# A change to a kernel

A Trainium2 kernel in Tile. Each change is traced through the code before it is run; then its result is given, and at the end why.

## The inputs

From the reference program:

~~~python
D_MODEL = 1024
BATCH = 1
SEQ = 256
DEPTH = 1
GRID_W = 64
CTX_LEN = 256
N_MIXERS = 2
N_CONV_LAYERS = (DEPTH + N_MIXERS - 1) // N_MIXERS
N_DELTA_LAYERS = DEPTH // N_MIXERS
CONV_WIDTH = 31
DN_HEADS = 8
DN_HEAD_DIM = D_MODEL // DN_HEADS
DN_SHORT_CONV = 5
DN_CHUNK = 64
N_DIRS = 2
DN_QKV = 3 * D_MODEL
DN_IN = 4 * D_MODEL + 2 * N_DIRS * DN_HEADS
FFN_HIDDEN = 4 * D_MODEL
EPS = 1e-6
DEPTH_2 = 2
BLOCK_Q = 128
MLA_HEADS = 6
MLA_Q_LORA = 384
MLA_KV_LORA = 256
MLA_NOPE = 64
MLA_ROPE = 32
MLA_V = 64
ROPE_THETA = 10000.0
DSA_HEADS = 5
DSA_DIM = 64
IDX_HEADS = 8
IDX_DIM = 64
DSA_TOPK = 256
SB_HEADS = 5
SB_DIM = 64
REL_BUCKETS = 32
REL_MAX_DIST = 128
D_FF = -(-8 * D_MODEL // (3 * 256)) * 256
PLE_DIM = 256
MIX_WIDTH = MLA_HEADS * MLA_V + DSA_HEADS * DSA_DIM + SB_HEADS * SB_DIM
D_IN = sum(IN_SPLITS)
_drawn_inputs = setup_inputs
def setup_inputs(seed=0):
    out = dict(first_inputs(seed))
    for name, value in second_inputs(seed + 1).items():
        if name != "x":
            out[name + "_2"] = value
    return out
def setup_inputs(seed=0):
    import zlib
    import numpy as np
    out = dict(_drawn_inputs(seed))
    spreads = {}
    factors = {'norm1_g': 5.307,
     'norm2_g': 3.363,
     'conv_b_pw1': 5.529,
     'conv_b_dw': 3.539,
     'conv_ln_g': 4.745,
     'conv_ln_b': 5.328,
     'conv_b_pw2': 4.036,
     'mla_q_norm_2': 7.229,
     'mla_kv_norm_2': 3.897,
     'ple_norm_2': 4.545}
    for name, (base, spread) in spreads.items():
        noise = np.random.default_rng([zlib.crc32(name.encode()), seed]).standard_normal(out[name].shape)
        drawn = base * np.exp(spread * noise) if base else spread * noise
        out[name] = __import__('jax').numpy.asarray(drawn.astype(out[name].dtype))
    for name, factor in factors.items():
        out[name] = (out[name] * factor).astype(out[name].dtype)
    return out
~~~

## The kernel

This version passes the check below. Parts that the changes do not touch are left out, as marked.

~~~python
import math
from contextlib import ExitStack
import numpy as np
import concourse.bass as bass
import concourse.tile as tile
from concourse import mybir
from concourse._compat import with_exitstack
F32 = mybir.dt.float32
F32R = mybir.dt.float32r
AF = mybir.ActivationFunctionType
ALU = mybir.AluOpType
P = 128
T = 256
D = 1024
KB = D // P
TAPS = 31
SEG = 64
NSEG = T // SEG
CIRC = SEG + TAPS // 2
NFREQ = (CIRC - 1) // 2
RANK = 1 + 3 * NFREQ
NHID = 4096 // P
NFF = 2816 // P
BIG = NFF * 512
ALL_K = list(range(KB))
PW2_EARLY, PW2_LATE = [0, 1, 2, 3], [4, 5, 6, 7]
WO_EARLY, WO_LATE = [6, 7, 3, 4], [5, 0, 1, 2]
EPS = 1e-6
# ... lines 29 to 37 stand in the diff
        plan.append((("mod",) + key, 2048, False))
    def mats(name, layer, n):
        for i in range(n):
            plan.append(((name, layer, i), 1024, True))
# ... lines 42 to 65 stand in the diff
        mats("w2", half, 16)
    for l in range(LAYERS):
        for i in range(4):
            plan.append((("v", l, i), 2 * VW, True))
        mats("in", l, 18)
        for name, n in (("ukv", 2), ("uq", 3)):
            for i in range(n):
                plan.append(((name, l, i), 768, True))
        for i in range(1 if l == 0 else 0, 2):
            plan.append((("pp", l, i), 1024, True))
        mats("wo", l, 8)
        mats("gu", l, 44)
        mats("dn", l, 22)
        mats("pg", l, 8)
    return plan
def _groups(plan):
    groups, i = [], 0
    while i < len(plan):
        n = 1
        if plan[i][2] and i + 1 < len(plan) and plan[i + 1][2] and plan[i][1] + plan[i + 1][1] <= 2048:
            n = 2
        groups.append(list(range(i, i + n)))
        i += n
    return groups
# ... lines 90 to 95 stand in the diff
_OFF = np.concatenate([[0], np.cumsum([384, 256, 32, 320, 64, 64, 512, 64, 8, 320, 320, 320])])
CQ, CKV, KR, DQ, DK, DV, IQ, IK, IW, SQ, SK, SV = [int(o) for o in _OFF[:-1]]
def _r(start, n):
    return list(range(start, start + n))
def _in_tiles():
# ... lines 101 to 112 left out
def _uq_cols():
    cols = []
    for h in range(6):
        b = 96 * h
        cols += _r(b, 96) + _r(b + 80, 16) + _r(b + 64, 16)
    return cols
# ... lines 119 to 127 left out
def _mixed(w, early, late):
    m = w.shape[1] // P
    b = w.reshape(w.shape[0] // P, P, m, P)
    first = b[early].transpose(1, 0, 2, 3).reshape(P, -1)
    then = b[late].transpose(1, 2, 0, 3).reshape(P, -1)
    return np.concatenate([first, then], axis=1)
def _flat_stream(a):
    parts = {}
    def cut(name, l, arr, width):
# ... lines 137 to 145 stand in the diff
            parts[("mod", "pair", piece, k)] = wm[:, k, piece * D : (piece + 2) * D]
    pw1 = a["conv_w_pw1"][0].reshape(KB, P, 2, 4, 256)
    halves = [pw1[k, :, :, q].reshape(P, 512) for q, k in PW1]
    cut("pw1", 0, np.concatenate(halves, axis=1), 1024)
    cut("pw2", 0, _mixed(a["conv_w_pw2"][0], PW2_EARLY, PW2_LATE), 1024)
    for half in range(2):
        w1 = a["mlp_w1"][0][:, half * 2048 : (half + 1) * 2048]
        if half == 0:
            w1 = np.concatenate([_mixed(w1[:, :D], ALL_K, []), _tiled(w1[:, D:])], axis=1)
        else:
            w1 = _tiled(w1)
        cut("w1", half, w1, 1024)
        cut("w2", half, _tiled(a["mlp_w2"][0][half * 2048 : (half + 1) * 2048]), 1024)
    for l in range(LAYERS):
# ... lines 160 to 164 left out
        both = np.concatenate([_tiled(ukv[:, UK_COLS]), _rows(ukv[:, UV_COLS]).reshape(P, -1)], axis=1)
# ... lines 166 to 168 left out
        gu = np.stack([_tiled(a["w_gate_2"][l]).reshape(P, NFF, 1024), _tiled(a["w_up_2"][l]).reshape(P, NFF, 1024)], axis=2)
        cut("gu", l, gu.reshape(P, -1), 1024)
        cut("dn", l, _tiled(a["w_down_2"][l]), 1024)
# ... lines 172 to 189 left out
def _vectors(a):
    def cols(v):
# ... lines 192 to 195 left out
    got = {
        "c": cols(a["c"]), "b_mod": cols(a["b_mod"]), "norm1_g": cols(a["norm1_g"]),
        "norm2_g": cols(a["norm2_g"]), "final_g": cols(a["final_g"]),
        "ln_g": cols(a["conv_ln_g"]), "ln_b": cols(a["conv_ln_b"]),
        "b_pw2": cols(a["conv_b_pw2"]), "attn_norm": cols(a["attn_norm_2"]), "ffn_norm": cols(a["ffn_norm_2"]),
        "ple_norm": cols(a["ple_norm_2"]), "final_norm": cols(a["final_norm_2"]),
        "q_norm": cols(a["mla_q_norm_2"]), "kv_norm": cols(a["mla_kv_norm_2"]), "rel": rel,
    }
    out = np.concatenate([got[n] for n in VEC], axis=1)
    return np.ascontiguousarray(out, dtype=np.float32)
# ... lines 206 to 208 left out
def _transforms():
    f = np.arange(1, NFREQ + 1)[None, :]
    turn = lambda n: 2 * np.pi * np.mod(n[:, None] * f, CIRC) / CIRC
    n = np.arange(SEG)
    j = TAPS // 2 - np.arange(TAPS)
    re_w, im_w = np.cos(turn(j)), -np.sin(turn(j))
    re_u, im_u = np.cos(turn(n)), -np.sin(turn(n))
    at = np.concatenate([np.ones((TAPS, 1)), re_w + im_w, re_w, im_w], axis=1)
    bt = np.concatenate([np.ones((SEG, 1)), re_u, im_u - re_u, re_u + im_u], axis=1)
    cos, sin = np.cos(turn(n)), np.sin(turn(n))
    ct = np.concatenate([np.ones((SEG, 1)), 2 * (cos - sin), -2 * sin, -2 * cos], axis=1).T / CIRC
    return at, bt, ct
# ... lines 221 to 227 stand in the diff
        pos += n
    return off, pos
CON, NCON = _const_layout()
CON_FIRST = CON["ident"][0]
def _constants():
    i = np.arange(P)
    row, col = i[:, None], i[None, :]
    ident = (row == col).astype(np.float32)
    ones = np.ones((P, P), np.float32)
    ntri = -(row >= col).astype(np.float32)
    strict = (row < col).astype(np.float32)
    sneg = np.where(row < col, 0.0, NEG)
    diag = np.where(col <= row, 0.0, NEG)
    cmask = np.concatenate([diag, np.zeros((P, P)), diag], axis=1)
    half = 16
    inv = np.float32(10000.0) ** (-np.arange(half, dtype=np.float32) / np.float32(half))
# ... lines 244 to 247 left out
    df = np.maximum(d, 1).astype(np.float32)
    large = 16 + (np.log(df / np.float32(16)) / np.float32(math.log(8.0)) * np.float32(16)).astype(np.int32)
    bucket = np.where(d < 16, d, np.minimum(large, 31))
    hot = (row == bucket[None, :]).astype(np.float32)
    at, bt, ct = (np.zeros((P, n)) for n in (RANK, RANK, SEG))
# ... lines 253 to 263 stand in the diff
LOOK = 2
RAWS = 3
class Weights:
    def __init__(self, nc, raw_pool, split_pool, stream, homes):
        self.nc, self.raw_pool, self.split_pool, self.stream = nc, raw_pool, split_pool, stream
# ... lines 269 to 271 left out
        for idx in GROUPS:
            self.goff.append(off)
            off += P * sum(PLAN[i][1] for i in idx)
        self.parts = {}
        self.half = {}
        self.left = {}
# ... lines 278 to 285 stand in the diff
            idx = GROUPS[g]
            w = sum(PLAN[j][1] for j in idx)
            if PLAN[idx[0]][2]:
                if not self.raw_free:
                    return
# ... lines 291 to 293 left out
            else:
                if not self.homes:
                    return
                t = self.home_of[idx[0]] = self.homes.pop(0)
# ... lines 298 to 300 left out
            for j in idx:
                self.parts[j] = t[:, pos : pos + PLAN[j][1]]
                pos += PLAN[j][1]
            self.next_group += 1
    def hi(self, upto):
        while self.next_split <= min(upto, len(PLAN) - 1):
            i = self.next_split
            if PLAN[i][2]:
                raw = self.parts.pop(i)
                hi = self.split_pool.tile([P, 1024], F32R, tag="hi", name=f"hi{i}")
                self.nc.scalar.copy(hi[:, : PLAN[i][1]], raw)
                if _pool_lo(PLAN[i][0]):
                    self._lo(i, raw, hi, self.nc.gpsimd)
                else:
                    self.half[i] = (raw, hi)
            self.next_split += 1
# ... lines 317 to 321 left out
    def _lo(self, i, raw, hi, eng):
        w = PLAN[i][1]
        lo = self.split_pool.tile([P, 1024], F32R, tag="lo", name=f"lo{i}")
        eng.tensor_sub(lo[:, :w], raw, hi[:, :w])
        self.parts[i] = (hi, lo)
# ... lines 327 to 331 left out
    def _look(self, i):
        n = LOOK
        while n and i + 1 < len(PLAN):
            i += 1
            n -= PLAN[i][2]
        return i
    def ahead(self, hi=False):
        if self.paused:
            return
        if hi:
            self.hi(self._look(self.at - 1))
        self.rest(self._look(self.at - 1))
    def get(self, key, hold=False):
        i = self.at
        assert PLAN[i][0] == key, (PLAN[i][0], key)
        if (self.paused or hold) and PLAN[i][2]:
            assert i in self.parts
# ... lines 349 to 356 stand in the diff
@with_exitstack
def tile_conformer_then_mixer(ctx: ExitStack, tc: tile.TileContext, stream, xT, pT, vec, con, rows_in, taps, out):
    nc = tc.nc
    ctx.enter_context(tc.manual_schedule())
    cp = ctx.enter_context(tc.tile_pool(name="cp", bufs=1))
    rawp = ctx.enter_context(tc.tile_pool(name="rawp", bufs=RAWS))
    spp = ctx.enter_context(tc.tile_pool(name="spp", bufs=LOOK + 1))
    xsp = ctx.enter_context(tc.tile_pool(name="xsp", bufs=2))
    tp = ctx.enter_context(tc.tile_pool(name="tp", bufs=2))
    big = ctx.enter_context(tc.tile_pool(name="big", bufs=1))
    dram = ctx.enter_context(tc.tile_pool(name="dram", bufs=1, space=bass.MemoryType.DRAM))
    pp_ = ctx.enter_context(tc.tile_pool(name="pp_", bufs=8, space=bass.MemoryType.PSUM))
    def bank(name):
        return pp_.tile([P, 512], F32, tag="b", name=name)
    vecs = cp.tile([P, NVEC], F32, name="vecs")
# ... lines 372 to 378 stand in the diff
        cp.tile([P, 2048], F32, tag="pp", name="home0"), xsp.tile([P, 2048], F32, tag="cx", name="home1", bufs=1),
    ]
    pair = xsp.tile([P, 2, 2048], F32, tag="xs", name="home2")
    homes += [pair[:, 0, :], pair[:, 1, :]]
    W = Weights(nc, rawp, spp, stream, homes)
    W.pump()
    def V(name, i=0, n=None):
        off, cnt = VEC[name]
        return vecs[:, off + i : off + i + (n if n is not None else cnt - i)]
    def C(name):
        off, cnt = CON[name]
        return cons[:, off : off + cnt]
# ... lines 391 to 396 stand in the diff
            try:
                next(g)
            except StopIteration:
                gens.remove(g)
# ... lines 401 to 404 left out
    def slot():
        step(stages)
        step(bg)
    def drain():
        while bg:
            slot()
    def ln_exp():
        nc.scalar.preload_act_table_set("natural_log_exp_and_others")
# ... lines 413 to 416 left out
    def split(xs, k, src):
        nc.scalar.copy(xs[:, k, :T], src)
        nc.vector.tensor_sub(xs[:, k, T:], src, xs[:, k, :T])
# ... lines 420 to 422 left out
    class Lag:
# ... lines 424 to 428 left out
        def flush(self):
# ... lines 430 to 432 left out
    def square(src):
        s = tp.tile([P, T], F32, tag="sq", name="sq", bufs=2)
        nc.scalar.activation(s, src, AF.Square)
        return s
    def square_add(acc, src, first, scale=1.0):
# ... lines 438 to 443 left out
    def square_of(m, acc, parts, alone=1):
        if m < KB - alone:
            square_add(acc, h[:, m, :], m == 0)
            parts[:] = [acc]
        else:
            parts.append(square(h[:, m, :]))
    def col_sum(*parts):
        ps = bank("cs_ps")
        for i, part in enumerate(parts):
            nc.tensor.matmul(ps[:, :T], ones, part, start=(i == 0), stop=(i == len(parts) - 1))
        return ps[:, :T]
    def tok_sum(*parts):
        ps = bank("ts_ps")
        for t in range(2):
            for i, part in enumerate(parts):
                nc.tensor.matmul(
                    ps[:, t : t + 1], part[:, t * P : (t + 1) * P], ones[:, 0:1],
                    start=(i == 0), stop=(i == len(parts) - 1),
                )
        return ps[:, :2]
    def mm3(ps, hi, lo, xs, k, first, last):
# ... lines 465 to 475 stand in the diff
            hi, lo = W.get((name, l, i0 + i))
# ... lines 477 to 486 stand in the diff
                    state["m"] += 1
                    state["k"] = 0
                if b == 3:
                    slot()
                    for d in due:
                        take(evac(*d))
                elif i == n_chunks - 1 and b in steps:
                    W.ahead()
                    step(stages)
            if i == n_chunks - 1:
                for d in done:
                    take(evac(*d))
                while stages and flush:
                    step(stages)
            else:
                W.ahead()
            slot()
            if after is not None:
                after(i)
    class Mixed:
        def __init__(self, name, l, xs, early, late, evac):
            self.name, self.l, self.xs, self.early, self.late, self.evac = name, l, xs, early, late, evac
# ... lines 509 to 512 left out
        def _mm(self, hi, lo, b, m, k, first, last):
            ps, s, xs = self.out(m), slice(b * P, (b + 1) * P), self.xs
            kw = dict(skip_group_check=True)
            nc.tensor.matmul(ps, hi[:, s], xs[:, k, :T], start=first and m < 4, stop=False, **kw)
            nc.tensor.matmul(ps, lo[:, s], xs[:, k, :T], start=False, stop=False, **kw)
            nc.tensor.matmul(ps, hi[:, s], xs[:, k, T:], start=False, stop=last, **kw)
        def step(self):
            if self.banks is None:
                self.banks = [bank("mx_ps") for _ in range(4)]
            hi, lo = W.get((self.name, self.l, self.i))
            k = self.early[self.i]
            last = self.i == len(self.early) - 1 and not self.late
            for m in range(8):
                self._mm(hi, lo, m, m, k, self.i == 0, last)
                if m == 3 and not W.paused:
                    slot()
            W.ahead()
            self.i += 1
        def finish(self, hold=False):
            nl, b = len(self.late), 0
            for m in range(8):
                for j, k in enumerate(self.late):
                    if b % 8 == 0:
                        hi, lo = W.get((self.name, self.l, self.i), hold=hold and b == 8 * nl - 8)
                        self.i += 1
                    self._mm(hi, lo, b % 8, m, k, False, j == nl - 1)
                    b += 1
                self.evac(m, self.out(m))
# ... lines 541 to 562 stand in the diff
        row = tp.tile([P, 512], F32, tag="modrow", name="modrow", bufs=1)
# ... lines 564 to 595 stand in the diff
        ps = bank("wf_ps")
        nc.tensor.matmul(ps[:RANK], C("at")[:TAPS], rows1[:TAPS, 512 * c : 512 * c + 512], start=True, stop=True)
        nc.vector.tensor_copy(wf[:RANK, 512 * c : 512 * c + 512], ps[:RANK])
# ... lines 599 to 639 stand in the diff
                bg.append(conv(t, c0, 256 * q + 256))
    stats = tp.tile([P, 2, 3, 6], F32, tag="lnstats", name="lnstats", bufs=1)
    def conv(t, c0, c1):
        n = c1 - c0
        xp = [bank("x_ps") for _ in range(2)]
        for s in range(2):
            r = slice(SEG * s, SEG * s + SEG)
            nc.tensor.matmul(xp[s][:RANK, :n], C("bt")[r], u[r, t, c0:c1], start=True, stop=True)
        yield
        for s in range(2):
            nc.vector.tensor_mul(prods[:RANK, 2 * t + s, c0:c1], xp[s][:RANK, :n], wf[:RANK, c0:c1])
        yield
        o = bank("c_ps")
        for s in range(2):
            nc.tensor.matmul(
                o[SEG * s : SEG * s + SEG, :n], C("ct")[: RANK + 1], prods[: RANK + 1, 2 * t + s, c0:c1],
                start=True, stop=True,
# ... lines 657 to 663 stand in the diff
            q, k = PW1[2 * i + j]
            if k == 0 and q not in gated:
                pw1_bias(q)
            s = slice(512 * j, 512 * j + 512)
            for t in range(2):
                xh, xl = (xs[:, k, T * part + P * t : T * part + P * t + P] for part in range(2))
                kw = dict(start=False, skip_group_check=True)
                nc.tensor.matmul(gated[q][t], xh, hi[:, s], stop=False, **kw)
                nc.tensor.matmul(gated[q][t], xh, lo[:, s], stop=False, **kw)
                nc.tensor.matmul(gated[q][t], xl, hi[:, s], stop=(k == KB - 1), **kw)
            if k == KB - 1:
                bg.append(glu(q))
# ... lines 676 to 704 stand in the diff
    rs = tp.tile([P, 384], F32, tag="t384", name="relrow", bufs=5)
    def bias_rows():
        ps = bank("rel_ps")
        nc.tensor.matmul(ps[:5, :384], V("rel")[:32], C("hot")[:32], start=True, stop=True)
        yield
        nc.scalar.copy(rs[:5], ps[:5, :384])
    def bias_tiles():
        nc.gpsimd.dma_start(rows, rs[:5])
        for hh in range(5):
            nc.gpsimd.dma_start(skew[hh, :P], rows[hh : hh + 1].to_broadcast([P, 384]))
        for hh in range(5):
            flat = skew[hh].rearrange("p c -> (p c)")
            for c0, base, n in ((0, 255, 128), (128, 127, 256)):
                src = flat[base : base + P * 383].rearrange("(p c) -> p c", c=383)[:, :n]
                nc.gpsimd.dma_start(biasr[:, hh, c0 : c0 + n], src)
            yield
    mv_ = tp.tile([P, 2, 2], F32, tag="lnmv", name="lnmv", bufs=1)
    rstd = tp.tile([P, 2], F32, tag="rt", name="rstd")
    for t in range(2):
        nc.vector.bn_aggr(mv_[:, t, :], stats[:, t].rearrange("p a b -> p (a b)"))
    rsqrt_(rstd, mv_[:, :, 1], 1.0)
    nc.scalar.preload_act_table_set("silu_and_others")
    for c in range(2):
        for t in range(2):
            part = cb[:, t, 512 * c : 512 * c + 512]
            nc.vector.tensor_scalar(part, part, mv_[:, t, 0:1], rstd[:, t : t + 1], ALU.subtract, ALU.mult)
    G2 = cp.tile([P, KB], F32, name="G2")
    gb = cp.tile([P, KB], F32, name="gb")
    nc.vector.tensor_mul(gb, mods[:, 2, :], V("b_pw2"))
    for b in range(KB):
        nc.gpsimd.tensor_scalar(h[:, b, :], h[:, b, :], gb[:, b : b + 1], None, ALU.add)
    xs = xsp.tile([P, KB, 512], F32R, tag="xs", name="xs_ln")
    accA = tp.tile([P, T], F32, tag="accA", name="accA")
    hg = bigf[:, 2048 : 2048 + KB * T].rearrange("p (k t) -> p k t", k=KB)
    parts = []
    def ev_pw2(m, ps):
        nc.vector.scalar_tensor_tensor(h[:, m, :], ps, mods[:, 2, m : m + 1], h[:, m, :], ALU.mult, ALU.add)
        square_of(m, accA, parts, 2)
        if m < KB - 2 and m % 2:
            nc.scalar.activation(hg[:, m, :], h[:, m, :], AF.Copy, scale=G2[:, m : m + 1])
# ... lines 745 to 773 stand in the diff
    ln_exp()
    pw2.finish()
    rbc = tp.tile([P, T], F32, tag="rbc", name="rbc")
    ps = col_sum(*parts)
    px = xsp.tile([P, 5, 512], F32R, tag="cx", name="px", bufs=1)
    for k in range(2):
        split(px, k, pTs0[:, k, :])
    W.hi(W.at + 2)
    rsqrt_(rbc, ps, 1.0 / D)
    xs = xsp.tile([P, KB, 512], F32R, tag="xs", name="xs_h2")
    pp0 = cp.tile([P, KB, T], F32, tag="pp", name="pp")
    hi, lo = W.get(("pp", 0, 0))
    pp_ps = [bank("pp_ps") for _ in range(2)]
    for m in range(4):
        for k in range(2):
            s = slice((2 * m + k) * P, (2 * m + k + 1) * P)
            mm3(pp_ps[m // 2][:, (m % 2) * T : (m % 2) * T + T], hi[:, s], lo[:, s], px, k, k == 0, k == 1)
    act_of = {}
    squares = {}
    def w1_square(m, ps):
        a = squares[m] = tp.tile([P, T], F32, tag="t256", name="actv", bufs=6)
        nc.scalar.activation(a, ps, AF.Relu)
        nc.vector.tensor_mul(a, a, a)
    def w1_split(m):
# ... lines 798 to 805 stand in the diff
        nc.vector.tensor_sub(act_of["act"][:, m, T:], a, act_of["act"][:, m, :T])
    xh2 = xs
    w1a = Mixed("w1", 0, xh2, ALL_K, [], None)
    first = W.at
    W.rest(first)
    def h2_scale(k):
        nc.vector.tensor_mul(hg[:, k, :], hg[:, k, :], rbc)
    h2_scale(0)
    h2_scale(1)
    W.paused = True
    for k in range(KB + 1):
        if k < KB:
            nc.scalar.activation(xh2[:, k, :T], hg[:, k, :], AF.Identity, bias=mods[:, 3, k : k + 1])
        if 0 < k and k + 1 < KB:
            h2_scale(k + 1)
        if k > 0:
            nc.vector.scalar_tensor_tensor(
                xh2[:, k - 1, T:], hg[:, k - 1, :], mods[:, 3, k - 1 : k], xh2[:, k - 1, :T], ALU.add, ALU.subtract
            )
            if k == KB:
                bigt = big.tile([P, BIG], F32R, tag="big", name="big1")
                act = act_of["act"] = bigt[:, : 16 * 512].rearrange("p (k t) -> p k t", k=16)
            w1a.step()
        if k == 1:
            W.rest(first + 1)
        if k in (2, 4):
            nc.vector.tensor_copy(pp0[:, k - 2 : k, :].rearrange("p k t -> p (k t)"), pp_ps[k // 2 - 1])
        if k > 1:
            slot()
            W.hi(first + k)
            W.rest(first + k)
    W.paused = False
    drain()
    W.ahead(hi=True)
    def early_tiles():
        order = [0, 4, 1, 5, 2, 6, 3, 7]
        for i in range(KB + 1):
            if i < KB:
                w1_square(order[i], w1a.out(order[i]))
            if i > 0:
# ... lines 846 to 869 stand in the diff
        bigf = big.tile([P, BIG], F32, tag="big", name=f"big_a{l}")
        pos = [0]
        def carve(n):
            s = slice(pos[0], pos[0] + n)
            pos[0] += n
            assert pos[0] <= BIG
            return bigf[:, s]
# ... lines 877 to 886 left out
        mix = xsp.tile([P, KB, 512], F32R, tag="xs", name=f"mix{l}")
        rr = tp.tile([P, T], F32, tag="rbc", name="rr")
        rt = tp.tile([P, 2], F32, tag="rt", name="rt")
        r1 = None if accB is None else tp.tile([P, T], F32, tag="r1", name="r1", bufs=1)
        def token_scales():
            if accB is None:
# ... lines 893 to 924 left out
        for i in range(4):
            hi, lo = W.get(("v", l, i))
# ... lines 927 to 954 left out
            t = tp.tile([P, T], F32, tag="t256", name="cfull", bufs=6)
# ... lines 956 to 1051 left out
        def value_out(g, vt, pT_):
# ... lines 1053 to 1056 left out
            pair = sorted([half[g // 2], (g, vt, pT_)], key=lambda one: one[0])
# ... lines 1058 to 1068 left out
        half = {}
# ... lines 1070 to 1102 left out
        def stick_head(g, qh, kh, vt):
# ... lines 1104 to 1114 left out
            nc.vector.tensor_mul(diagonal(sp), diagonal(sp), C("strict")[:, None, :].to_broadcast([P, 2, P]))
            yield
            yield
            kw = dict(start=False, stop=True, skip_group_check=True)
            nc.tensor.matmul(ps[:, 0:256], C("ntri"), sp[:, 0:256], **kw)
            nc.tensor.matmul(ps[:, 128:256], C("nones"), sp[:, 256:384], **kw)
            nc.tensor.matmul(ps[:, 256:384], C("ntri"), sp[:, 256:384], **kw)
            yield
            nc.vector.tensor_add(diagonal(z), diagonal(z), C("sneg")[:, None, :].to_broadcast([P, 2, P]))
# ... lines 1124 to 1170 left out
        hi, lo = W.get(("ukv", l, 0))
# ... lines 1172 to 1180 left out
        hi, lo = W.get(("ukv", l, 1))
# ... lines 1182 to 1197 left out
        for i in range(4):
            done = []
            if i < 3:
                hi, lo = W.get(("uq", l, i))
# ... lines 1202 to 1216 left out
        i0 = 1 if l == 0 else 0
# ... lines 1218 to 1221 left out
        accF = tp.tile([P, T], F32, tag="accA", name="accF")
        xf = xsp.tile([P, KB, 512], F32R, tag="xs", name=f"xf{l}")
        lag, parts = Lag(), []
        def ev_o(m, ps):
# ... lines 1226 to 1228 left out
            def rest():
                nc.vector.scalar_tensor_tensor(xf[:, m, T:], h[:, m, :], g, xf[:, m, :T], ALU.mult, ALU.subtract)
                square_of(m, accF, parts)
            lag.push(rest)
        wo = Mixed("wo", l, mix, WO_EARLY, WO_LATE, ev_o)
        for k in WO_EARLY:
            while k not in mixed:
# ... lines 1236 to 1238 left out
        drain()
        wo.finish(hold=True)
        W.hi(W.at + 1)
        lag.flush()
        W.ahead(hi=True)
        bigt = big.tile([P, BIG], F32R, tag="big", name=f"big_f{l}")
        act = bigt[:, : NFF * 512].rearrange("p (k t) -> p k t", k=NFF)
        rf = tp.tile([P, T], F32, tag="rbc", name="rf")
        def norm_of(dst):
            yield
            ln_exp()
            ps = col_sum(*parts)
            yield
            rsqrt_(dst, ps, 1.0 / D)
        bg.append(norm_of(rf))
# ... lines 1254 to 1277 stand in the diff
        xnext = None if last else xsp.tile([P, KB, 512], F32R, tag="xs", name=f"xn{l}")
        sums = []
        def ev_pg(m, ps):
            t = tp.tile([P, T], F32, tag="t256", name="plg", bufs=6)
            nc.vector.tensor_mul(t, ps, rp)
            yield
            nc.scalar.activation(t, t, AF.Sigmoid)
            if m == KB - 1:
                ln_exp()
# ... lines 1287 to 1290 left out
            g = V("final_norm", m, 1) if last else V("attn_norm", KB * (l + 1) + m, 1)
            if not last:
                nc.scalar.activation(xnext[:, m, :T], h[:, m, :], AF.Copy, scale=g)
            if m < KB - 1 or not last:
                square_of(m, accN, sums, 1 + last)
# ... lines 1296 to 1298 left out
            if last:
# ... lines 1300 to 1307 left out
    state = (xs, [accA], [accB])
    for l in range(LAYERS):
        state = layer(l, *state)
    rn = tp.tile([P, T], F32, tag="rbc", name="rn")
# ... lines 1312 to 1337 left out
~~~

## The check

Each version is built for the chip and then run in the instruction-level simulator with its race detector on. The run must end, and the outputs must be finite and agree with the reference within bounds. A version can fail by a data race, a semaphore race, a deadlock, NaN or inf, wrong values, a read of memory that it has not written, or a refusal by the build. The simulator fills memory that was never written with NaN and refuses most reads of bytes that still belong to an earlier tile. Tile gives a tile its slot at its first write; tiles of one tag take their slots in the order in which the code first writes them, while other ready work may be reordered; a deadlock over slots is found when the kernel is built.

## Change 1, to the kernel above

~~~diff
--- before.py
+++ after.py
@@ -29,9 +29,9 @@
 NEG = -1.0e30
 VW = 392
 LAYERS = 2
-PW1 = [(q, k) for q in range(3) for k in range(4)]
-PW1_EARLY = len(PW1) // 2
-PW1 += [(q, k) for q in range(3) for k in range(4, 8)] + [(3, k) for k in range(8)]
+PW1 = [(q, k) for c in range(4) for q in range(3) for k in (2 * c, 2 * c + 1)] + [(3, k) for k in range(8)]
+PW1_EARLY = 9
+PW1_MODS = {1: 1, 4: 2, 7: 3}
 def _plan():
     plan = []
     def mod(*key):
@@ -42,24 +42,33 @@
     def pw1(*chunks):
         for i in chunks:
             plan.append((("pw1", 0, i), 1024, True))
-    for j in range(4):
-        mod("first", 0, j)
-    pw1(0, 1, 2, 3)
-    for j in range(4):
-        mod("first", 1, j)
+    def first(c):
+        mod("first", c, 0)
+        mod("first", c, 1)
+    def pw2(*chunks):
+        for i in chunks:
+            plan.append((("pw2", 0, i), 1024, True))
+    first(0)
+    pw1(0)
+    first(1)
+    pw1(1, 2, 3)
+    first(2)
     pw1(4, 5)
-    for n in range(5):
-        pw1(PW1_EARLY + 2 * n, PW1_EARLY + 2 * n + 1)
-        mod("pair", 2, n)
-    for k in range(5, 8):
-        mod("pair", 2, k)
-    for n in range(2):
-        for i in (2 * n, 2 * n + 1):
-            plan.append((("pw2", 0, i), 1024, True))
-        for k in range(4 * n, 4 * n + 4):
-            mod("pair", 4, k)
-    for i in range(4, 8):
-        plan.append((("pw2", 0, i), 1024, True))
+    first(3)
+    pw1(6, 7, 8, 9)
+    for n in range(4):
+        mod("pair", 2, 2 * n)
+        mod("pair", 2, 2 * n + 1)
+        if n < 3:
+            pw1(10 + 2 * n, 11 + 2 * n)
+    mod("pair", 4, 0)
+    pw2(0, 1)
+    for k in range(1, 4):
+        mod("pair", 4, k)
+    pw2(2, 3)
+    for k in range(4, 8):
+        mod("pair", 4, k)
+    pw2(4, 5, 6, 7)
     plan.append((("pp", 0, 0), 1024, True))
     for half in range(2):
         mats("w1", half, 16)
@@ -90,6 +99,7 @@
 PLAN = _plan()
 GROUPS = _groups(PLAN)
 GROUP_OF = {i: g for g, idx in enumerate(GROUPS) for i in idx}
+INDEX = {item[0]: i for i, item in enumerate(PLAN)}
 def _pool_lo(key):
     name, i = key[0], key[2]
     return name in ("pw2", "pg") or (name == "in" and i >= 8 and i % 2 == 0) or (name == "wo" and i >= 4)
@@ -137,9 +147,9 @@
         for i in range(arr.shape[1] // width):
             parts[(name, l, i)] = arr[:, i * width : (i + 1) * width]
     wm = _rows(a["w_mod"][0])
-    for c in range(2):
-        for j in range(4):
-            cols = [wm[:, k, p * D + 512 * c : p * D + 512 * c + 512] for k in (2 * j, 2 * j + 1) for p in range(2)]
+    for c in range(4):
+        for j in range(2):
+            cols = [wm[:, k, p * D + 256 * c : p * D + 256 * c + 256] for k in range(4 * j, 4 * j + 4) for p in range(2)]
             parts[("mod", "first", c, j)] = np.concatenate(cols, axis=1)
     for piece in (2, 4):
         for k in range(KB):
@@ -221,7 +231,7 @@
 def _const_layout():
     off, pos = {}, 0
     for name, n in (
-        ("ones", 128), ("at", RANK), ("bt", RANK), ("ct", SEG), ("sel2", 2), ("sel4", 4), ("ident", 128), ("ntri", 128), ("nones", 128), ("strict", 128), ("sneg", 128),
+        ("ones", 128), ("at", RANK), ("bt", RANK), ("ct", SEG), ("sel1", 1), ("sel4", 4), ("ident", 128), ("ntri", 128), ("nones", 128), ("strict", 128), ("sneg", 128),
         ("cmask", 384), ("cs", 256), ("hot", 384),
     ):
         off[name] = (pos, n)
@@ -253,11 +263,11 @@
     at[:TAPS], one_bt, ct[:RANK] = _transforms()
     bt[:SEG] = bt[SEG:] = one_bt
     ct[RANK] = 1.0
-    sel2, sel4 = np.zeros((P, 2)), np.zeros((P, 4))
+    sel1, sel4 = np.zeros((P, 1)), np.zeros((P, 4))
     for g in range(4):
-        sel2[32 * g, g % 2] = sel4[32 * g, g] = 1.0
+        sel1[32 * g, 0] = sel4[32 * g, g] = 1.0
     got = {
-        "at": at, "bt": bt, "ct": ct, "sel2": sel2, "sel4": sel4, "ident": ident, "ones": ones, "ntri": ntri, "nones": -ones, "strict": strict, "sneg": sneg,
+        "at": at, "bt": bt, "ct": ct, "sel1": sel1, "sel4": sel4, "ident": ident, "ones": ones, "ntri": ntri, "nones": -ones, "strict": strict, "sneg": sneg,
         "cmask": cmask, "cs": cs, "hot": hot,
     }
     return np.ascontiguousarray(np.concatenate([got[n] for n in CON], axis=1), dtype=np.float32)
@@ -278,8 +288,8 @@
         self.home_of = {}
         self.raw_free = RAWS
         self.next_split = self.next_group = 0
-        self.at = 0
         self.paused = False
+        self.at = self._next(0)
     def pump(self):
         while self.next_group < len(GROUPS):
             g = self.next_group
@@ -349,8 +359,16 @@
         elif PLAN[i][2]:
             self.hi(self._look(i))
             self.rest(i)
-        self.at += 1
+        self.at = self._next(i + 1)
         return self.parts.pop(i)
+    def _next(self, i):
+        while i < len(PLAN) and not PLAN[i][2]:
+            i += 1
+        return i
+    def whole(self, key):
+        i = INDEX[key]
+        assert not PLAN[i][2]
+        return i, self.parts.pop(i)
     def used(self, i):
         self.homes.append(self.home_of.pop(i))
         self.pump()
@@ -372,7 +390,17 @@
     cons = cp.tile([P, NCON], F32, name="cons")
     h = cp.tile([P, KB, T], F32, name="h")
     nc.sync.dma_start(vecs, vec)
+    bigf = big.tile([P, BIG], F32, tag="big", name="big0")
+    xn = bigf[:, 0 : KB * T].rearrange("p (k t) -> p k t", k=KB)
+    cb = bigf[:, 0 : 2 * D].rearrange("p (t c) -> p t c", t=2)
+    u = bigf[:, 2048 : 2048 + 2 * D].rearrange("p (t c) -> p t c", t=2)
+    prods = bigf[:, 4096 : 4096 + NSEG * D].rearrange("p (s c) -> p s c", s=NSEG)
+    wf = bigf[:, 8192 : 8192 + D]
+    rows1 = bigf[:, 9216 : 9216 + 2 * D]
+    nc.scalar.dma_start(rows1[:TAPS, :D], taps)
+    nc.scalar.dma_start(rows1[32:33, :], rows_in[:, : 2 * D])
     nc.scalar.dma_start(cons[:, :CON_FIRST], con[:, :CON_FIRST])
+    nc.scalar.dma_start(prods[RANK : RANK + 1], rows_in[:, None, 2 * D :].to_broadcast([1, NSEG, D]))
     nc.sync.dma_start(h, xT)
     xs = xsp.tile([P, KB, 512], F32R, tag="xs", name="xs_h1")
     homes = [
@@ -391,6 +419,10 @@
     ident, ones = C("ident"), C("ones")
     epst = cp.tile([P, 1], F32, name="epst")
     nc.vector.memset(epst, EPS)
+    cz = cp.tile([P, KB, 32], F32, name="cz")
+    nc.vector.memset(cz, 0.0)
+    nc.scalar.preload_act_table_set("silu_and_others")
+    nc.scalar.activation(cz[:, :, 0], V("c"), AF.Silu)
     bg, stages = [], []
     def step(gens):
         for g in list(gens):
@@ -465,11 +497,14 @@
         nc.tensor.matmul(ps, hi, xs[:, k, :T], start=first, stop=False)
         nc.tensor.matmul(ps, lo, xs[:, k, :T], start=False, stop=False)
         nc.tensor.matmul(ps, hi, xs[:, k, T:], start=False, stop=last)
+    def mm_wide(ps, hi, lo, xs, k, first, last):
+        nc.tensor.matmul(ps, hi, xs[:, k, :], start=first, stop=False, skip_group_check=True)
+        nc.tensor.matmul(ps[:, :T], lo, xs[:, k, :T], start=False, stop=last, skip_group_check=True)
     def take(work):
         if work is not None:
             stages.append(work)
             next(work)
-    def gemm(name, l, n_chunks, xs, nk, evac, m0=0, i0=0, after=None, flush=True, steps=(5,)):
+    def gemm(name, l, n_chunks, xs, nk, evac, m0=0, i0=0, after=None, flush=True, steps=(5,), wide=False):
         state = {"m": m0, "k": 0, "ps": None}
         due, done = [], []
         for i in range(n_chunks):
@@ -477,10 +512,10 @@
             due, done = done, []
             for b in range(1024 // P):
                 if state["k"] == 0:
-                    state["ps"] = bank("g_ps")[:, :T]
+                    state["ps"] = bank("g_ps")[:, : 2 * T if wide else T]
                 k = state["k"]
                 s = slice(b * P, (b + 1) * P)
-                mm3(state["ps"], hi[:, s], lo[:, s], xs, k, k == 0, k == nk - 1)
+                (mm_wide if wide else mm3)(state["ps"], hi[:, s], lo[:, s], xs, k, k == 0, k == nk - 1)
                 state["k"] += 1
                 if state["k"] == nk:
                     done.append((state["m"], state["ps"]))
@@ -541,22 +576,18 @@
                 if m < KB - 2:
                     W.ahead()
                 slot()
-    cz = cp.tile([P, KB, 32], F32, name="cz")
-    nc.vector.memset(cz, 0.0)
-    nc.scalar.activation(cz[:, :, 0], V("c"), AF.Silu)
     mods = cp.tile([P, 6, KB], F32, name="mods")
     mod_cols = bank("mod_cols")
     mod_ps = {}
     def mod_chunk(what, which, j):
         if j == 0:
             mod_ps[0] = bank("mod_ps")
-        i = W.at
-        w = W.get(("mod", what, which, j))
+        i, w = W.whole(("mod", what, which, j))
         for g in range(4):
-            k = 2 * j + g // 2 if what == "first" else j
+            k = 4 * j + g if what == "first" else j
             nc.tensor.matmul(
                 mod_ps[0][32 * g : 32 * g + 32, :], cz[:, k, :], w[:, 512 * g : 512 * g + 512],
-                start=(j == 0), stop=(j == (3 if what == "first" else KB - 1)),
+                start=(j == 0), stop=(j == (1 if what == "first" else KB - 1)),
             )
         W.used(i)
     def mod_columns(what, which):
@@ -564,32 +595,36 @@
         nc.scalar.copy(row, mod_ps[0])
         yield
         yield
-        p = which if what == "pair" else 0
-        c = slice(0, 2) if what == "pair" else slice(which, which + 1)
-        at = lambda a: a.rearrange("p (q c b) -> p q c b", q=6, c=2)[:, p : p + 2, c, :]
-        cols = at(mod_cols[:, :48])
-        for b in range(4):
-            nc.tensor.matmul(
-                cols[:, :, :, b], row[:, b * P : (b + 1) * P], C("sel4" if what == "pair" else "sel2"), start=True, stop=True
-            )
+        if what == "pair":
+            at = lambda a: a.rearrange("p (q c b) -> p q c b", q=6, c=2)[:, which : which + 2]
+            cols = at(mod_cols[:, :48])
+            for b in range(4):
+                nc.tensor.matmul(cols[:, :, :, b], row[:, b * P : (b + 1) * P], C("sel4"), start=True, stop=True)
+        else:
+            at = lambda a: a.rearrange("p (q k) -> p q k", q=6)[:, :2, 2 * which : 2 * which + 2]
+            cols = at(mod_cols[:, :48])
+            for b in range(4):
+                nc.tensor.matmul(
+                    cols[:, b // 2, b % 2 : b % 2 + 1], row[:, b * P : (b + 1) * P], C("sel1"), start=True, stop=True
+                )
         yield
         nc.vector.tensor_add(at(mods.rearrange("p q k -> p (q k)")), cols, at(V("b_mod")))
-    bigf = big.tile([P, BIG], F32, tag="big", name="big0")
-    xn = bigf[:, 0 : KB * T].rearrange("p (k t) -> p k t", k=KB)
-    cb = bigf[:, 0 : 2 * D].rearrange("p (t c) -> p t c", t=2)
-    u = bigf[:, 2048 : 2048 + 2 * D].rearrange("p (t c) -> p t c", t=2)
-    prods = bigf[:, 4096 : 4096 + NSEG * D].rearrange("p (s c) -> p s c", s=NSEG)
-    wf = bigf[:, 8192 : 8192 + D]
-    rows1 = bigf[:, 9216 : 9216 + 2 * D]
-    nc.scalar.dma_start(rows1[:TAPS, :D], taps)
-    nc.scalar.dma_start(rows1[32:33, :], rows_in[:, : 2 * D])
-    nc.scalar.dma_start(prods[RANK : RANK + 1], rows_in[:, None, 2 * D :].to_broadcast([1, NSEG, D]))
     ln_exp()
+    b_hi, b_lo = (xs[32:33, k : k + 3, :].rearrange("p k t -> p (k t)") for k in (2, 5))
+    ones_r = xs[32:33, 0, T : T + P]
+    b_in = rows1[32:33, : 3 * 512]
+    nc.vector.tensor_copy(ones_r, ones[32:33, :])
+    nc.vector.tensor_copy(b_hi, b_in)
+    nc.vector.tensor_sub(b_lo, b_in, b_hi)
     accA = tp.tile([P, T], F32, tag="accA", name="accA")
     nc.scalar.activation(accA, h[:, 0, :], AF.Square)
+    parts = []
     for k in range(1, KB):
-        s = square(h[:, k, :])
-        nc.vector.tensor_add(accA, accA, s)
+        if k < KB - 1:
+            s = square(h[:, k, :])
+            nc.vector.tensor_add(accA, accA, s)
+        else:
+            parts = [square(h[:, k, :]), accA]
     rbc = tp.tile([P, T], F32, tag="rbc", name="rbc")
     G1 = cp.tile([P, KB], F32, name="G1")
     for c in range(2):
@@ -599,41 +634,53 @@
     gated = {}
     def pw1_bias(q):
         gated[q] = [bank("g_ps") for _ in range(2)]
+        kw = dict(skip_group_check=True)
+        s = slice(512 * q, 512 * q + 512)
         for ps in gated[q]:
-            nc.tensor.matmul(
-                ps, ones[32:33, :], rows1[32:33, 512 * q : 512 * q + 512], start=True, stop=False, skip_group_check=True
-            )
-    mod_chunk("first", 0, 0)
-    ps = col_sum(accA)
+            if q < 3:
+                nc.tensor.matmul(ps, ones_r, b_hi[:, s], start=True, stop=False, **kw)
+                nc.tensor.matmul(ps, ones_r, b_lo[:, s], start=False, stop=False, **kw)
+            else:
+                nc.tensor.matmul(ps, ones[32:33, :], rows1[32:33, s], start=True, stop=False, **kw)
+    for q in range(2):
+        pw1_bias(q)
+    ps = col_sum(*parts)
     rsqrt_(rbc, ps, 1.0 / D)
     nc.scalar.preload_act_table_set("sigmoid_and_others")
-    for k in range(KB):
-        nc.vector.tensor_mul(xn[:, k, :], h[:, k, :], rbc)
-    for j in range(1, 4):
-        mod_chunk("first", 0, j)
     sh = mods[:, 0, :]
-    first = mod_columns("first", 0)
-    next(first)
-    for q in range(3):
-        pw1_bias(q)
-    W.hi(W.at + 1)
+    def quarter(c):
+        mod_chunk("first", c, 0)
+        mod_chunk("first", c, 1)
+        work = mod_columns("first", c)
+        next(work)
+        return work
+    def normed(k0, k1):
+        for k in range(k0, k1):
+            nc.vector.tensor_mul(xn[:, k, :], h[:, k, :], rbc)
+    work = quarter(0)
+    pw1_bias(2)
+    W.hi(W.at)
+    normed(0, 2)
     W.rest(W.at)
-    for _ in first:
+    for _ in work:
         pass
     def modulated(c):
-        s = slice(4 * c, 4 * c + 4)
-        nc.vector.scalar_tensor_tensor(G1[:, s], mods[:, 1, s], 1.0, V("norm1_g", 4 * c, 4), ALU.add, ALU.mult)
-        for k in range(4 * c, 4 * c + 4):
+        s = slice(2 * c, 2 * c + 2)
+        nc.vector.scalar_tensor_tensor(G1[:, s], mods[:, 1, s], 1.0, V("norm1_g", 2 * c, 2), ALU.add, ALU.mult)
+        for k in range(2 * c, 2 * c + 2):
             nc.scalar.activation(xs[:, k, :T], xn[:, k, :], AF.Identity, bias=sh[:, k : k + 1], scale=G1[:, k : k + 1])
             nc.vector.tensor_scalar(xn[:, k, :], xn[:, k, :], G1[:, k : k + 1], sh[:, k : k + 1], ALU.mult, ALU.add)
             nc.vector.tensor_sub(xs[:, k, T:], xn[:, k, :], xs[:, k, :T])
     modulated(0)
+    normed(2, KB)
     def glu(q):
         for t in range(2):
             sg = tp.tile([P, T], F32, tag="t256", name="sg", bufs=6)
             nc.scalar.activation(sg, gated[q][t][:, 256:], AF.Sigmoid)
             nc.vector.tensor_mul(u[:, t, 256 * q : 256 * q + 256], gated[q][t][:, :256], sg)
             yield
+        if q == 3:
+            ln_exp()
         if q > 0:
             c0 = 0 if q == 1 else 256 * q
             for t in range(2):
@@ -657,7 +704,7 @@
             )
         yield
         nc.scalar.copy(cb[:, t, c0:c1], o[:, :n])
-        nc.vector.bn_stats(stats[:, t, max(c0 // 256 - 1, 0), :], cb[:, t, c0:c1])
+        nc.vector.bn_stats(stats[:, t, max(c0 // 256 - 1, 0), :], o[:, :n])
     def pw1_chunk(i):
         hi, lo = W.get(("pw1", 0, i))
         for j in range(2):
@@ -676,29 +723,27 @@
             if j == 1:
                 W.ahead()
             slot()
-    for i in range(4):
+    for i in range(PW1_EARLY):
+        c = PW1_MODS.get(i)
+        if c is not None:
+            work = quarter(c)
         pw1_chunk(i)
-    for j in range(4):
-        mod_chunk("first", 1, j)
-    second = mod_columns("first", 1)
-    next(second)
-    pw1_chunk(4)
-    for _ in second:
-        pass
-    modulated(1)
-    pw1_chunk(5)
+        if c is not None:
+            for _ in work:
+                pass
+            modulated(c)
     nc.scalar.dma_start(cons[:, CON_FIRST:], con[:, CON_FIRST:])
     pTs0 = embedding(0)
-    for n in range(5):
-        for i in (PW1_EARLY + 2 * n, PW1_EARLY + 2 * n + 1):
-            pw1_chunk(i)
-        mod_chunk("pair", 2, n)
-    ln_exp()
-    for k in range(5, 8):
+    for i in range(PW1_EARLY, 16):
+        pw1_chunk(i)
+        mod_chunk("pair", 2, i - PW1_EARLY)
+    mod_chunk("pair", 2, 7)
+    bg.append(mod_columns("pair", 2))
+    later = list(range(KB))
+    while bg:
         slot()
-        mod_chunk("pair", 2, k)
-    bg.append(mod_columns("pair", 2))
-    drain()
+        if later[0] < 4:
+            mod_chunk("pair", 4, later.pop(0))
     biasr = cp.tile([P, 5, 384], F32, name="biasr")
     rows = dram.tile([5, 384], F32, name="rows")
     skew = dram.tile([5, P + 1, 384], F32, name="skew")
@@ -745,29 +790,29 @@
         else:
             nc.vector.tensor_scalar_mul(hg[:, m, :], h[:, m, :], G2[:, m : m + 1])
     pw2 = Mixed("pw2", 0, xs, PW2_EARLY, PW2_LATE, ev_pw2)
-    normed = {}
+    acts = {}
     def ln_act(k):
         ps = bank("tr_ps")
         for t in range(2):
             nc.tensor.transpose(ps[:, P * t : P * t + P], cb[:, t, P * k : P * k + P], ident)
-        n = normed[k] = tp.tile([P, T], F32, tag="t256", name="lnx", bufs=6)
+        n = acts[k] = tp.tile([P, T], F32, tag="t256", name="lnx", bufs=6)
         nc.scalar.activation(n, ps[:, :T], AF.Silu, scale=V("ln_g", k, 1), bias=V("ln_b", k, 1))
     for k in range(KB + 2):
         if k < KB:
             ln_act(k)
         if 0 < k <= KB:
-            split(xs, k - 1, normed[k - 1])
+            split(xs, k - 1, acts[k - 1])
         if k > 1:
             slot()
         j = k - 2
         if j in PW2_EARLY:
             pw2.step()
-            if j % 2:
-                for n in range(4):
-                    mod_chunk("pair", 4, 2 * j - 2 + n)
-                if j == 3:
-                    bg.append(mod_columns("pair", 4))
+            if later:
+                mod_chunk("pair", 4, later.pop(0))
         if j == 4:
+            while later:
+                mod_chunk("pair", 4, later.pop(0))
+            bg.append(mod_columns("pair", 4))
             bg.append(bias_rows())
     drain()
     nc.vector.scalar_tensor_tensor(G2, mods[:, 4, :], 1.0, V("norm2_g"), ALU.add, ALU.mult)
@@ -798,8 +843,10 @@
         split(act_of["act"], m, squares[m])
     def ev_w1(m, ps):
         a = tp.tile([P, T], F32, tag="t256", name="actv", bufs=6)
-        nc.scalar.activation(a, ps, AF.Relu)
-        nc.vector.tensor_mul(a, a, a)
+        nc.scalar.copy(a, ps[:, T:])
+        yield
+        nc.vector.tensor_add(a, ps[:, :T], a)
+        nc.vector.scalar_tensor_tensor(a, a, 0.0, a, ALU.max, ALU.mult)
         yield
         nc.scalar.copy(act_of["act"][:, m, :T], a)
         yield
@@ -846,24 +893,25 @@
                 w1_split(order[i - 1])
             yield
     bg.append(early_tiles())
-    gemm("w1", 0, 8, xh2, KB, ev_w1, m0=8, i0=8, after=lambda i: bg.append(bias_tiles()) if i == 2 else None)
-    def ev_w2a(m, ps):
-        nc.vector.scalar_tensor_tensor(h[:, m, :], ps, mods[:, 5, m : m + 1], h[:, m, :], ALU.mult, ALU.add)
-    gemm("w2", 0, 16, act, 16, ev_w2a)
+    gemm("w1", 0, 8, xh2, KB, ev_w1, m0=8, i0=8, wide=True, after=lambda i: bg.append(bias_tiles()) if i == 2 else None)
+    def add_gated(m, ps):
+        for half in (ps[:, :T], ps[:, T:]):
+            nc.vector.scalar_tensor_tensor(h[:, m, :], half, mods[:, 5, m : m + 1], h[:, m, :], ALU.mult, ALU.add)
+    gemm("w2", 0, 16, act, 16, add_gated, wide=True)
     bigt = big.tile([P, BIG], F32R, tag="big", name="big2")
     act = act_of["act"] = bigt[:, : 16 * 512].rearrange("p (k t) -> p k t", k=16)
-    gemm("w1", 1, 16, xh2, KB, ev_w1)
+    gemm("w1", 1, 16, xh2, KB, ev_w1, wide=True)
     accA = tp.tile([P, T], F32, tag="accA", name="accA")
     accB = tp.tile([P, T], F32, tag="accB", name="accB")
     fa = cp.tile([P, KB], F32, name="fa")
     nc.vector.tensor_mul(fa, V("final_g"), V("attn_norm", 0, KB))
     xs = xsp.tile([P, KB, 512], F32R, tag="xs", name="xs_l0")
     def ev_w2(m, ps):
-        nc.vector.scalar_tensor_tensor(h[:, m, :], ps, mods[:, 5, m : m + 1], h[:, m, :], ALU.mult, ALU.add)
+        add_gated(m, ps)
         split_scaled(xs, m, h[:, m, :], fa[:, m : m + 1])
         square_add(accA, h[:, m, :], m == 0)
         square_add(accB, h[:, m, :], m == 0, scale=V("final_g", m, 1))
-    gemm("w2", 1, 16, act, 16, ev_w2)
+    gemm("w2", 1, 16, act, 16, ev_w2, wide=True)
     def layer(l, xs, accA, accB):
         last = l == LAYERS - 1
         pTs = pTs0 if l == 0 else embedding(l)
@@ -1254,24 +1302,30 @@
         sgf = {}
         def ev_gu(m, ps):
             k = m // 2
+            t = tp.tile([P, T], F32, tag="t256", name="gate" if m % 2 == 0 else "upv", bufs=6)
+            nc.scalar.copy(t, ps[:, T:])
+            yield
+            nc.vector.tensor_add(t, ps[:, :T], t)
+            nc.vector.tensor_mul(t, t, rf)
+            yield
             if m % 2 == 0:
-                sg = tp.tile([P, T], F32, tag="t256", name="sgf", bufs=6)
-                nc.vector.tensor_mul(sg, ps, rf)
-                nc.scalar.activation(sg, sg, AF.Silu)
-                sgf[k] = sg
-            else:
-                t = tp.tile([P, T], F32, tag="t256", name="upv", bufs=6)
-                nc.vector.tensor_mul(t, ps, rf)
-                nc.vector.tensor_mul(t, t, sgf[k])
-                split(act, k, t)
-        gemm("gu", l, 44, xf, KB, ev_gu)
+                nc.scalar.activation(t, t, AF.Silu)
+                sgf[k] = t
+                return
+            nc.vector.tensor_mul(t, t, sgf[k])
+            yield
+            nc.scalar.copy(act[:, k, :T], t)
+            yield
+            nc.vector.tensor_sub(act[:, k, T:], t, act[:, k, :T])
+        gemm("gu", l, 44, xf, KB, ev_gu, wide=True)
         accP = tp.tile([P, T], F32, tag="accA", name="accP")
         xg = xsp.tile([P, KB, 512], F32R, tag="xs", name=f"xg{l}")
         def ev_dn(m, ps):
-            nc.vector.tensor_add(h[:, m, :], ps, h[:, m, :])
+            nc.vector.tensor_add(h[:, m, :], ps[:, :T], h[:, m, :])
+            nc.vector.tensor_add(h[:, m, :], ps[:, T:], h[:, m, :])
             split_scaled(xg, m, h[:, m, :], V("ple_norm", KB * l + m, 1))
             square_of(m, accP, parts)
-        gemm("dn", l, 22, act, NFF, ev_dn)
+        gemm("dn", l, 22, act, NFF, ev_dn, wide=True)
         rp = tp.tile([P, T], F32, tag="rbc", name="rp")
         bg.append(norm_of(rp))
         accN = tp.tile([P, T], F32, tag="accB", name="accN")
~~~

### Trace

1. Hunks in order.
- `PW1` becomes quarter-major; `PW1_EARLY = 9`, `PW1_MODS`.
- `_plan`: eight "first" chunks, new interleaving; `INDEX`.
- Host layout of "first": 256 columns, four k, two pieces; `sel1` replaces `sel2`.
- `Weights`: `at` skips unsplit items; `whole`.
- `bigf` and its DMAs, and `cz`, move to the top.
- `mm_wide`, `wide` gemms over a full bank.
- `mod_chunk`, `mod_columns` rewritten.
- `b_hi`, `b_lo`, `ones_r` in partition 32 of `xs`.
- New order of `pw1_bias`, `quarter`, `modulated` (tag "b", 8 banks).
- `bn_stats` reads PSUM `o`.
- pw1 and pair loops; `ev_w1`, `add_gated`, `ev_gu`, `ev_dn`.

2. "first" layout. `cols` runs k outer, p inner, 256 each: 2048 columns, and block g is k = 4j+g holding [piece 0 | piece 1]. `k = 4 * j + g` agrees. Quadrant g sums k = g and 4+g; `sel1` has ones at rows 0, 32, 64, 96 and adds the four. Block b of `row` is piece b//2, channel block 2c + b%2, which is `cols[:, b // 2, b % 2 : b % 2 + 1]`. Each of these matmuls has `start=True, stop=True`, so cleared bits leave the neighbouring columns' data intact. The indices agree.

3. Homes. `whole` pops `self.parts[i]` at trace time, so the chunk must be pumped. Four homes, `RAWS = 3`. The plan interleaves mods with pw1 groups: first(0), [0], first(1), [1,2], [3], first(2), [4,5], first(3), [6,7], [8,9], pair 2 ×2, [10,11], ... The first pump fills four homes and three raws, stopping at first(2). `quarter(0)` frees two homes, which pumps first(2); `W.rest` frees raw [0] for [4,5]. `quarter(1)` frees homes for first(3). `quarter(2)` and `quarter(3)` free homes for pair 2, k = 0..3, once chunks 1 to 5 release their raws. Each `mod_chunk("pair", 2, ·)` then frees a home for the next. The raw release itself is in lines left out.

4. Does the plan match consumption? pw1 entries: 0; 1,2,3; 4,5; 6,7,8,9; then `pw1(10 + 2 * n, 11 + 2 * n)` for n < 3 gives 10 to 15. Sixteen chunks, matching `len(PW1)` = 32 halves. `W.get` asserts the key at `self.at`, and `_next` skips mods, so order holds.

5. Are the bias rows overwritten before use? `b_hi` is `xs[32, 2:5]`, `b_lo` is `xs[32, 5:8]`, 1536 values each; `ones_r` is `xs[32, 0, 256:384]`. The vector ops write them after `rows1` and `cons` are loaded. `pw1_bias(0..2)` are all traced before `modulated(0)` writes `xs[:, 0, T:]`, so the reads come first and Tile orders the overwrite. q = 3 reads `ones` and `rows1[32:33, 1536:2048]`, both loaded. Both inputs of `tensor_sub(b_lo, b_in, b_hi)` start at partition 32. Lhs and rhs of the matmul both start at partition 32, both float32r.

6. Is each `xs[:, k]` written before pw1 reads it? Chunk i = 3c + q covers k = 2c, 2c+1 for q < 3. `modulated(1)` follows chunk 1, before chunk 3; `modulated(2)` follows chunk 4, before chunk 6; `modulated(3)` follows chunk 7, before chunk 9. `normed(2, KB)` precedes them all. `glu(0)`, `glu(1)`, `glu(2)` start at chunks 9, 10, 11; q = 3 runs chunks 12 to 15.

7. Bank count. `mod_cols` lives until the pair 4 columns, and `gated[0..2]` hold six banks: seven. One is left.
- `cs_ps` is released by `rsqrt_`; the reader of `mod_ps`, `nc.scalar.copy(row, mod_ps[0])`, is traced before the next quarter.
- `mod_cols` is first written after `pw1_bias(2)` and reads `row`, so `mod_ps` has had its last reader; at that point gated six are held, and `mod_cols` makes seven.
- Chunk 9: pair 2 `mod_ps` takes the eighth and holds it until after chunk 15. `glu(0)` frees two banks through the slots of chunks 9 and 10.
- `glu(1)` is appended in chunk 10 at j = 1: t=0 in that slot, t=1 in chunk 11 slot 0, `conv` ×2 appended in slot 1, where `glu(2)` also does t=0.
- Chunk 12: held are `mod_cols`, `mod_ps`, `gated[2][1]`; `pw1_bias(3)` takes two: five. Slot 0: `glu(2)` t=1 frees one, the two convs take four `x_ps`: eight.
- Slot 1: their `tensor_mul` frees four; `glu(2)` appends two convs.
- Chunk 13 slot 0: two `c_ps`, then four `x_ps`: 4 + 6 = 10 banks wanted against 8.

8. Does step 7 deadlock? The second new conv's `x_ps` waits. It needs a release from the first convs' `o` (readers `scalar.copy` and `bn_stats`, traced in slot 1) or from the first new conv's `tensor_mul`, also slot 1. Those readers depend only on matmuls traced before the waiting one. On ScalarE, what stands before the copy is `W.hi` copies of later chunks into tag "hi" with three slots. Chunk 13's `get` splits up to 15 before its matmuls, needing chunk 12's slot, whose matmuls precede the wait. At j = 1, `W.ahead()` calls only `rest`, writing "lo" up to item `_look(at - 1)`, chunk 15, which takes chunk 12's slot: free. On VectorE the order in slot 1 is `bn_stats` for both old convs and then the muls; neither the `bn_stats` nor the first new conv's muls need the blocked matmul first. Two banks free and the wait ends. No cycle.

9. After chunk 15. `mod_columns("pair", 2)` is appended after `glu(3)`, which has done t=0. Slot 1: `glu(3)` t=1, copy of `row`, freeing the pair 2 bank; pair 4 `mod_ps` is allocated. Four `x_ps` plus two `c_ps` plus `mod_cols` and `mod_ps` make at most eight. `later[0] < 4` stops at four pops, so `later` never empties there. In the ln loop, four `mx_ps`, `mod_cols`, `mod_ps` leave two for `tr_ps` and `rel_ps`. pair 4, k = 4..7 follow the four `pw2.step()` calls; the plan places them after pw2(2,3), pumped as raws release. `drain()` precedes `G2`.

10. `bn_stats` on `o[:, :n]` reads the bank ScalarE also reads. The Trainium skill, PSUM — Partial Sum Buffer, states that two engines reading one bank and quadrant collide. Both access one tile, and Tile serializes two engines on the same bank of a tile. The same covers `scalar.copy(a, ps[:, T:])` beside `tensor_add(a, ps[:, :T], a)`, which is also ordered through `a`. One PSUM input each.

11. `mm_wide`: hi times [xh | xl] into 512 columns with `start=first`, lo times xh added to the first 256. Halves sum to the three `mm3` terms. `max(a, 0) * a` equals squared ReLU. `add_gated` is linear in the two halves.

12. Stage timing. `ev_gu` has up to five parts; each chunk steps stages at b = 3 (`slot()`, then `take`) and at the closing `slot()`. Gate m: copy at b = 3 of chunk i, add and mul at its end, Silu and `sgf[k] = t` at b = 3 of i+1. Up m+1 starts there, adds at the end, reads `sgf[k]` at b = 3 of i+2: set. Live "t256" tiles stay at two or three of six. The final flush steps stages in list order, gate before up, and drains before the next gemm reads `act`.

13. Weighing. No certain fault shows in the printed lines. The residual risks are the bank pressure of steps 7 and 8 and a trace-time miss in `whole`, whose raw release is unprinted. The riskiest new access is the fifth and sixth bank request at chunk 13, closed by `nc.scalar.copy(cb[:, t, c0:c1], o[:, :n])` with `bn_stats`. The forecast is a pass.

Verdict before the run: it passes the check (chance of passing: 66 in 100).

### Result

The version passed the check. It also gave the right result on a Trainium2 chip.

## Why change 1 passed

A near version failed with a data race:

~~~text
PsumBankConflict: PSUM bank conflict (core 0): PE WRITE(g_ps_146) and the earlier PE WRITE(g_ps_146) both use PSUM bank 6, partitions 0-31, and nothing orders them: the earlier instruction is PE instruction #3 and engine PE is only synchronized with PE instructions through #0. PSUM collision: two Tensor Engine matmuls from different row tiles (stationary operands at SBUF partitions 32 and 64, tiling mode 32x128) write the same PSUM bank quadrant (partitions 0-127 and 0-127) without ordering. The PE array runs different row tiles of one tiling mode concurrently; on trn2 this is NRT error 1004 (PSUM_COLLISION) at 4 or more fp32 columns per matmul and silently wrong sums at 1-2 columns.
[cut]
~~~

From that version to this one:

~~~diff
--- before.py
+++ after.py
@@ -611,8 +611,8 @@
         nc.vector.tensor_add(at(mods.rearrange("p q k -> p (q k)")), cols, at(V("b_mod")))
     ln_exp()
-    b_hi, b_lo = (xs[p : p + 1, 4:7, :].rearrange("p k t -> p (k t)") for p in (32, 64))
-    ones_r = xs[:, 7, :P]
+    b_hi, b_lo = (xs[32:33, k : k + 3, :].rearrange("p k t -> p (k t)") for k in (2, 5))
+    ones_r = xs[32:33, 0, T : T + P]
     b_in = rows1[32:33, : 3 * 512]
-    nc.vector.tensor_copy(ones_r, ones)
+    nc.vector.tensor_copy(ones_r, ones[32:33, :])
     nc.vector.tensor_copy(b_hi, b_in)
     nc.vector.tensor_sub(b_lo, b_in, b_hi)
@@ -639,6 +639,6 @@
         for ps in gated[q]:
             if q < 3:
-                nc.tensor.matmul(ps, ones_r[32:33, :], b_hi[:, s], start=True, stop=False, **kw)
-                nc.tensor.matmul(ps, ones_r[64:65, :], b_lo[:, s], start=False, stop=False, **kw)
+                nc.tensor.matmul(ps, ones_r, b_hi[:, s], start=True, stop=False, **kw)
+                nc.tensor.matmul(ps, ones_r, b_lo[:, s], start=False, stop=False, **kw)
             else:
                 nc.tensor.matmul(ps, ones[32:33, :], rows1[32:33, s], start=True, stop=False, **kw)
~~~

The tightest new spot is the bias seed in `pw1_bias`: for q < 3 two one-row matmuls accumulate into the same `g_ps` bank, one on `b_hi[:, s]` with `start=True`, one on `b_lo[:, s]` with `start=False`. The Trainium skill, PSUM — Partial Sum Buffer, states that TensorE writes from different row tiles of one tiling mode into one bank and quadrant collide and must be ordered by software. The Trainium skill, TensorE: Matmul & The Clock Gate, states that the row tile follows the start partition of the operands.

The lines that keep it right are `xs[32:33, k : k + 3, :]` for `k in (2, 5)` and `ones_r = xs[32:33, 0, T : T + P]`. Both matmuls take the same stationary `ones_r` at partition 32, so they share one row tile, and queue order is enough. `b_hi` and `b_lo` are separated along the free axis, 1536 values each.

The near version placed `b_lo` at partition 64 and used `ones_r[32:33, :]` then `ones_r[64:65, :]`. The message names exactly that: two PE writes to `g_ps_146` in bank 6, "stationary operands at SBUF partitions 32 and 64, tiling mode 32x128", unordered. Message and skill page agree that on trn2 this is error 1004 at 512 columns; no chip run of the near version is shown. This version also gave the right result on a chip.

The trace in hindsight. Step 5 held the deciding fact, "Lhs and rhs of the matmul both start at partition 32", but used it only for operand legality. It never asked whether the `b_hi` and `b_lo` matmuls share a row tile, and step 13 named bank pressure as the riskiest access instead.

Step 9 gives a true but loose bound in "Four `x_ps` plus two `c_ps` plus `mod_cols` and `mod_ps` make at most eight": `glu(3)` appends two convs that run alone and in step, so the peak is four `x_ps` plus those two banks, six; `c_ps` follows their release.

Step 3 rested on the left-out raw release. The pass settles it and the slot wait of steps 7 and 8.

To carry over. When a change adds short-contraction matmuls that write one PSUM bank and quadrant back to back, compare the start partitions of their stationary operands: different 32-partition row tiles of one tiling mode run concurrently and collide unless something orders them, so hi and lo rows summed into one bank with nothing ordering the two matmuls belong on the same partition.
